# A change to a kernel

A Trainium2 kernel in raw Bass. Each change is traced through the code before it is run; then its result is given, and at the end why.

## The inputs

From the reference program:

~~~python
D_MODEL = 2048
BATCH = 1
SEQ = 256
DEPTH = 1
CHUNK = 64
MEM_LEN = 256
MIX = D_MODEL
EPS = 1e-6
NEG = -1e30
MLA_HEADS = 6
MLA_NOPE = 128
MLA_ROPE = 64
MLA_V = 128
MLA_Q_RANK = 512
MLA_KV_RANK = 256
ROPE_THETA = 10000.0
Q_BLOCK = 128
SSM_INNER = 768
SSM_HEAD_DIM = 64
SSM_HEADS = SSM_INNER // SSM_HEAD_DIM
SSM_GROUPS = 2
SSM_STATE = 128
SSM_CONV = 4
SSM_CONV_DIM = SSM_INNER + 2 * SSM_GROUPS * SSM_STATE
SWA_HEADS = 8
SWA_KV_HEADS = 2
SWA_HEAD_DIM = 64
SWA_WINDOW = 128
SWA_WINDOW_CHUNKS = SWA_WINDOW // CHUNK
X_HEADS = 4
X_HEAD_DIM = 128
D_FF = 5632
FFN_CONV = 3
MLA_COLS = MLA_Q_RANK + MLA_KV_RANK + MLA_ROPE
SSM_COLS = SSM_INNER + SSM_CONV_DIM + SSM_HEADS
SWA_COLS = (SWA_HEADS + 2 * SWA_KV_HEADS) * SWA_HEAD_DIM
IN_COLS = MLA_COLS + SSM_COLS + SWA_COLS
OUT_COLS = MLA_HEADS * MLA_V + SSM_INNER + SWA_HEADS * SWA_HEAD_DIM
kernel_name = "hybrid_mla_ssd_swa_stream_encoder"
~~~

The reference program's inputs, by name, type and shape:

~~~text
x: float32 [1, 256, 2048]
mem: float32 [1, 256, 2048]
positions: int32 [1, 256]
norm_mix: float32 [1, 2048]
w_in: float32 [1, 2048, 3660]
mla_q_norm: float32 [1, 512]
mla_w_uq: float32 [1, 512, 1152]
mla_kv_norm: float32 [1, 256]
mla_w_ukv: float32 [1, 256, 1536]
mla_out_norm: float32 [1, 768]
ssm_conv_w: float32 [1, 4, 1280]
ssm_conv_b: float32 [1, 1280]
ssm_dt_bias: float32 [1, 12]
ssm_a_log: float32 [1, 12]
ssm_d: float32 [1, 12]
ssm_norm: float32 [1, 768]
swa_sinks: float32 [1, 8]
swa_out_norm: float32 [1, 512]
w_out: float32 [1, 2048, 2048]
norm_cross: float32 [1, 2048]
norm_mem: float32 [1, 2048]
cross_wq: float32 [1, 2048, 512]
cross_wkv: float32 [1, 2048, 1024]
cross_wo: float32 [1, 512, 2048]
norm_ffn: float32 [1, 2048]
ffn_w_up: float32 [1, 2048, 11264]
ffn_conv_w: float32 [1, 3, 11264]
ffn_conv_b: float32 [1, 11264]
ffn_w_down: float32 [1, 5632, 2048]
norm_final: float32 [2048]
~~~

## The kernel

This version passes the check below. Parts that the changes do not touch are left out, as marked.

~~~python
from contextlib import ExitStack
import numpy as np
import concourse.bass as bass
from concourse import mybir
F32, F32R, I32 = mybir.dt.float32, mybir.dt.float32r, mybir.dt.int32
ALU, ACT, AX = mybir.AluOpType, mybir.ActivationFunctionType, mybir.AxisListType
P = 128
T = 256
TT = T // P
D = 2048
KD = D // P
M = 256
EPS = 1e-6
NEG = -1e30
FF = 5632
FT = FF // P
RING = 3
CH = 2048
MLA_H, NOPE, ROPE, VD = 6, 128, 64, 128
SSM_H = 12
SWA_H, SWA_D = 8, 64
X_H, X_D = 4, 128
COL_KR, COL_Z, COL_XBC, COL_DT, COL_Q = 768, 832, 1600, 2880, 2892
N_XK, N_XV, N_CQ, N_KRDT, N_XBC, N_QKV, N_ZA, N_U, N_ZB, N_OUT, N_WQ, N_WO, N_FFN = 0, 4, 8, 14, 15, 25, 31, 34, 38, 41, 57, 61, 65
GROUP = 12
GROUPS = FT // 4
V_MIX, V_CROSS, V_FFN, V_CQ, V_CKV, V_MLA, V_SSM, V_SWA, V_CB = 0, 16, 32, 48, 52, 54, 60, 66, 70
V_ROWS_A = 80
V_CW = V_ROWS_A
V_FW = V_CW + 40
# ... lines 31 to 33 left out
C_ID, C_ONE, C_MLA, C_SWA, C_CAUSAL, C_INV, C_SGN = 0, 128, 256, 640, 1024, 1408, 1409
C_ALL = 1410
A_MLA, A_X = SWA_H, SWA_H + MLA_H
# ... lines 37 to 42 left out
        for t, (lo, nk) in enumerate(((0, P), (P, T))):
# ... lines 44 to 56 left out
def products(n):
    extra = {N_U: 3, N_U + 1: 3, N_U + 2: 6, N_U + 3: 1}
    return n + 1 + sum(v for m, v in extra.items() if m <= n)
class Signal:
    def __init__(self, sem):
        self.sem, self.n = sem, 0
class Engine:
    def __init__(self, eng):
        self.eng, self.last = eng, None
    def mark(self, ins, signal):
        ins.then_inc(signal.sem, 1)
        signal.n = signal.n + 1
        self.last = signal
    def settle(self):
        self.eng.wait_ge(self.last.sem, self.last.n)
def encoder(nc, x, mem, positions, norm_mix, w_in, mla_q_norm, mla_w_uq, mla_kv_norm, mla_w_ukv, mla_out_norm,
# ... lines 73 to 76 left out
    with ctx:
# ... lines 78 to 80 left out
        def S(name):
            if name not in signals:
                signals[name] = Signal(ctx.enter_context(nc.semaphore(name)))
            return signals[name]
        raw = sb("raw", [P, RING, CH])
        hi = sb("hi", [P, RING, CH], F32R)
        lo = sb("lo", [P, RING, CH], F32R)
        uh = sb("uh", [P, KD, T], F32R)
        ul = sb("ul", [P, KD, T], F32R)
        ch = sb("ch", [P, 6, T], F32R)
        cl = sb("cl", [P, 6, T], F32R)
        tab = sb("tab", [P, C_ALL])
        vecs = sb("vecs", [P, V_ALL])
        small = sb("small", [P, 112])
        arena = sb("arena", [P, 20400])
        bank = [ctx.enter_context(nc.psum_tensor(f"bank{i}", [P, 512], F32)) for i in range(8)]
        ident, ones = tab[:, C_ID:C_ID + P], tab[:, C_ONE:C_ONE + P]
# ... lines 98 to 112 left out
        convraw, convacc = at(4096, RING, T), at(4864, RING, T)
# ... lines 114 to 134 left out
        mems, xs, junk = at(2560, TT, D), at(6656, TT, D), at(10752, D)
# ... lines 136 to 139 left out
        junk_v = at(15104, D)
        mem_diag, x_diag = at(17152, TT, P), at(17408, TT, P)
        mem_scale = at(17664, T)
        hres = at(2048 + 14000, TT, D)
        hwork = at(6144, TT, D)
        hjunk = at(2048, 4, 512)
# ... lines 146 to 148 left out
        gfin = at(13568, D)
        hf_diag, hf_scale = at(12800, TT, P), at(15616, T)
        s_ss, s_var, s_std, s_r, s_t = 0, 2, 4, 6, 8
        s_dcol, s_sink, s_nsink = 10, 16, 24
        s_cols = 32
        s_dall = 96
        stat = sb("stat", [P, 2, 8])
        pick = sb("pick", [SSM_H, SSM_H], F32R)
        acum_h = sb("acum_h", [SSM_H, T], F32R)
        acum_l = sb("acum_l", [SSM_H, T], F32R)
        mem_r = sb("mem_r", [P, TT])
        mixed = sb("mixed", [P, 4, 6])
# ... lines 161 to 166 stand in the diff
            def raw_free(n):
                sp.wait_ge(S("lo_ready").sem, n - RING + 1)
            def load(n, src, shape, slot=None, off=0):
                slot = n % RING if slot is None else slot
                size = int(np.prod(shape))
                dst = raw[:, slot, off:off + size]
                if len(shape) == 2:
                    dst = dst.rearrange("p (a b) -> p a b", b=shape[1])
                    sp.dma_start(dst, src).then_inc(S(f"raw_landed{slot}").sem, 16)
                else:
                    dst = dst.rearrange("p (a b c) -> p a b c", b=shape[1], c=shape[2])
                    sp.dma_start(dst, src).then_inc(S(f"raw_landed{slot}").sem, 16)
            def rows(w):
                return w[0].rearrange("(k p) c -> p k c", p=P)
            for q in range(4):
                sp.dma_start(mems[:, :, q * 512:(q + 1) * 512],
                             mem[0].rearrange("(t p) d -> p t d", p=P)[:, :, q * 512:(q + 1) * 512]).then_inc(S(f"mem_landed{q}").sem, 16)
                if q % 2:
                    half = q // 2
                    sp.dma_start(raw[:, 0, half * CH // 2:(half + 1) * CH // 2].rearrange("p (a b) -> p a b", b=P),
                                 rows(cross_wkv)[:, half * KD // 2:(half + 1) * KD // 2, 0:P]).then_inc(
                                     S("raw_landed0" if half else "first_landed").sem, 16)
            for q in range(4):
                sp.wait_ge(S(f"mem_landed{q}").sem, 16)
# ... lines 191 to 195 left out
            sp.dma_start(tab[:, 2 * P:], table[:, 2 * P:]).then_inc(vectors, 16)
            at_row = 0
            for v, n in ((norm_mix, 16), (norm_cross, 16), (norm_ffn, 16), (mla_q_norm, 4),
                         (mla_kv_norm, 2), (mla_out_norm, 6), (ssm_norm, 6), (swa_out_norm, 4), (ssm_conv_b, 10)):
                sp.dma_start(vrows[at_row:at_row + n, 0, :], v.rearrange("l (r c) -> (l r) c", c=P)).then_inc(vectors, 16)
                at_row += n
            sp.dma_start(vrows[0:40, 1, :], ssm_conv_w[0].rearrange("k (r c) -> (k r) c", c=P)).then_inc(vectors, 16)
            for k in range(3):
                sp.dma_start(vrows[0:2 * FT, 2 + k, :], ffn_conv_w[0, k].rearrange("(r c) -> r c", c=P)).then_inc(vectors, 16)
            sp.dma_start(vrows[0:2 * FT, 5, :], ffn_conv_b[0].rearrange("(r c) -> r c", c=P)).then_inc(vectors, 16)
            for t in range(TT):
                sp.dma_start(xs[:, t, :], x[0, t * P:(t + 1) * P, :]).then_inc(S("x_landed").sem, 16)
            sp.dma_start(posi.bitcast(I32), positions[0].partition_broadcast(P)).then_inc(S("pos_landed").sem, 16)
            sp.dma_start(small[:, s_dall:s_dall + SSM_H], ssm_d[0].partition_broadcast(P)).then_inc(S("params_landed").sem, 16)
            sp.dma_start(small[:, s_sink:s_sink + SWA_H], swa_sinks[0].partition_broadcast(P)).then_inc(S("params_landed").sem, 16)
            sp.dma_start(row12[:, 0:1], ssm_dt_bias.rearrange("l h -> h l")).then_inc(S("params_landed").sem, 16)
            sp.dma_start(row12[:, 1:2], ssm_a_log.rearrange("l h -> h l")).then_inc(S("params_landed").sem, 16)
# ... lines 213 to 215 left out
            def load_columns(first, count, w, col):
                v = rows(w)
                with sp.Fori(0, count // RING) as i:
                    for s in range(RING):
                        n = first + s
                        sp.wait_ge(S("lo_ready").sem, i * RING + (n - RING + 1))
                        load(n, v[:, :, bass.ds(i * (RING * P) + (col + s * P), P)], (KD, P))
                for s in range(count // RING * RING, count):
                    raw_free(first + s)
                    load(first + s, v[:, :, col + s * P:col + (s + 1) * P], (KD, P))
            load_columns(N_CQ, 6, w_in, 0)
            raw_free(N_KRDT)
            slot = raw[:, N_KRDT % RING, :].rearrange("p (k c) -> p k c", c=P)
            for lo_, hi_, col in ((0, ROPE, COL_KR), (ROPE, ROPE + SSM_H, COL_DT)):
                sp.dma_start(slot[:, :, lo_:hi_], rows(w_in)[:, :, col:col + hi_ - lo_]).then_inc(
                    S(f"raw_landed{N_KRDT % RING}").sem, 16)
# ... lines 232 to 236 left out
            def load4(n, parts):
                raw_free(n)
                off = 0
                for src, k, h, e in parts:
                    dst = raw[:, n % RING, off:off + k * h * e].rearrange("p (k h e) -> p k h e", h=h, e=e)
                    for kt in range(k):
                        sp.dma_start(dst[:, kt], src[:, kt]).then_inc(S(f"raw_landed{n % RING}").sem, 16)
# ... lines 244 to 249 left out
            for m, (g, cb) in enumerate(OUT_CHUNKS):
                raw_free(N_OUT + m)
                load(N_OUT + m, rows(w_out)[:, 4 * g:4 * g + 4, cb * 512:(cb + 1) * 512], (4, 512))
                if m == 2:
                    sp.wait_ge(S("out_done").sem, A_X)
                    for t in range(TT):
                        sp.dma_start(hres[:, t, :], x[0, t * P:(t + 1) * P, :]).then_inc(S("residual_landed").sem, 16)
# ... lines 257 to 260 left out
                raw_free(N_WO + cb)
                load(N_WO + cb, rows(cross_wo)[:, :, cb * 512:(cb + 1) * 512], (4, 512))
            sp.wait_ge(S("mix_added").sem, 24)
            sp.dma_start(gfin[:, :], norm_final.partition_broadcast(P)).then_inc(S("gfin_landed").sem, 16)
            with sp.Fori(0, GROUPS) as i:
                for c in range(GROUP):
                    n = N_FFN + c
                    sp.wait_ge(S("lo_ready").sem, i * GROUP + (n - RING + 1))
                    if c < 8:
                        col = (c % 2) * FF + (c // 2) * P
                        load(n, rows(ffn_w_up)[:, :, bass.ds(i * (4 * P) + col, P)], (KD, P))
# ... lines 272 to 283 stand in the diff
        def _(act):
            a = Engine(act)
            def split(n, i=None, per=GROUP):
                act.wait_ge(S(f"raw_landed{n % RING}").sem, landed_at(n, i, per))
                if i is not None or n >= RING:
# ... lines 289 to 294 stand in the diff
            def block_squares(name, added, cb, first):
                for t in range(TT):
                    act.wait_ge(S(added).sem, first + t)
                    if cb >= 2:
                        a.settle()
                    a.mark(act.activation(hjunk[:, (TT * cb + t) % 4, :], hres[:, t, cb * 512:(cb + 1) * 512], ACT.Square,
                                          accum_out=parts[:, t, cb:cb + 1]), S(f"{name}_parts"))
            def mixed_root(name, c0, c1):
                act.wait_ge(S(f"{name}_var").sem, 1)
                a.mark(act.activation(mixed[:, 1, c0:c1], mixed[:, 0, c0:c1], ACT.Sqrt), S(f"{name}_std"))
            def mixer_hi(name, src, n, dst_h, g_col):
                a.settle()
                for k in range(n):
                    a.mark(act.activation(dst_h[:, k, :], src[:, k, :], ACT.Copy,
                                          scale=vecs[:, g_col + k:g_col + k + 1]), S(f"{name}_hi"))
            def token_hi(name, g, g_col, b):
                act.wait_ge(S(f"{name}_turned").sem, g + 1)
                for k in (2 * g, 2 * g + 1):
                    a.mark(act.activation(uh[:, k, :], bank[b][:, (k % 2) * T:(k % 2 + 1) * T], ACT.Copy,
                                          scale=vecs[:, g_col + k:g_col + k + 1]), S(f"{name}_hi"))
            def squares(name, src, sq, n):
                a.settle()
                a.mark(act.activation(sq[:, 0:n * T], src.rearrange("p a b -> p (a b)"), ACT.Square), S(f"{name}_sq"))
            def root(name, tmp):
                act.wait_ge(S(f"{name}_var").sem, 1)
                a.mark(act.activation(tmp[:, 1, :], tmp[:, 0, :], ACT.Sqrt), S(f"{name}_std"))
            def feature_hi(name, src, n, dst_h, g_col):
                act.wait_ge(S(f"{name}_scaled").sem, 1)
                for k in range(n):
                    a.mark(act.activation(dst_h[:, k, :], src[:, k, :], ACT.Copy,
                                          scale=vecs[:, g_col + k:g_col + k + 1]), S(f"{name}_hi"))
            def attend_exp(j):
                act.wait_ge(S("negmax_ready").sem, j + 1)
                st = stat[:, j % 2, :]
                if j < A_MLA:
                    for t in range(TT):
                        act.activation(st[:, 4 + t:5 + t], small[:, s_sink + j:s_sink + j + 1], ACT.Exp, bias=st[:, t:t + 1])
                for t in range(TT):
                    c0, c1 = span(j, t)
                    ins = act.activation(ssb[:, j % 2, c0:c1], ssb[:, j % 2, c0:c1], ACT.Exp,
                                         bias=st[:, t:t + 1], accum_out=st[:, 2 + t:3 + t])
                a.mark(ins, S("exp_done"))
            def attend_turned(j):
# ... lines 338 to 341 left out
                a.mark(act.copy(pts[:, j % 2, 0:w], bank[5 + j % 2][:, 0:w]), S("probsT_copied"))
            def attend_out(pair):
                act.wait_ge(S("out_done").sem, 2 * pair + 2)
                if pair < A_MLA // 2:
                    ins = act.copy(o_swa[:, pair, :], bank[7][:, 0:T])
                elif pair < A_X // 2:
                    k = 2 * pair - A_MLA
                    ins = act.copy(o_mla[:, k:k + 2, :], bank[7][:, :].rearrange("p (a b) -> p a b", b=T))
                else:
                    k = 2 * pair - A_X
                    ins = act.copy(ch[:, k:k + 2, :], bank[7][:, :].rearrange("p (a b) -> p a b", b=T))
                a.mark(ins, S("out_copied"))
            def wait_product(n):
                act.wait_ge(S("products_done").sem, products(n))
            def take(n, b, dst):
                wait_product(n)
                a.mark(act.copy(dst, bank[b][:, 0:T]), S("tile_taken"))
# ... lines 359 to 386 left out
            for n in range(N_XV, N_XV + 4):
                if n > N_XV:
                    for g in (2 * (n - N_XV) - 2, 2 * (n - N_XV) - 1):
                        act.wait_ge(S("products_done").sem, products(n - 1))
# ... lines 391 to 410 left out
            def conv_first(n):
                c = n - N_XBC
                wait_product(n)
                if c >= RING:
                    act.wait_ge(S("xbc_ready").sem, c - RING + 1)
                a.mark(act.activation(convacc[:, n % RING, :], bank[n % 3][:, 0:T], ACT.Identity,
                                      scale=vecs[:, V_CW + 30 + c:V_CW + 31 + c], bias=vecs[:, V_CB + c:V_CB + c + 1]), S("conv_first"))
# ... lines 418 to 472 left out
            def take_u(n):
                first = products(n - 1)
# ... lines 475 to 477 left out
                for m, dst in enumerate(dsts):
                    act.wait_ge(S("products_done").sem, first + m + 1)
# ... lines 480 to 502 left out
            act.wait_ge(S("products_done").sem, products(N_OUT - 1))
            mixer_hi("mla", o_mla, 6, uh[:, 10:16, :], V_MLA)
            for n in range(N_OUT + 1, N_OUT + 16):
                cb, step_ = (n - N_OUT - 4) // 3, (n - N_OUT - 4) % 3
                if n == N_OUT + 4:
                    act.wait_ge(S("products_done").sem, products(n - 1))
# ... lines 509 to 517 left out
                if cb >= 1 and step_ == 0:
                    block_squares("hx", "mix_added", cb - 1, 9 + 4 * cb - 2)
# ... lines 520 to 523 left out
            block_squares("hx", "mix_added", 3, 23)
            for g in (6, 7):
                token_hi("hx", g, V_CROSS, hx_bank(g))
            token_root("hx")
# ... lines 528 to 543 left out
            for n in range(N_WO, N_WO + 4):
# ... lines 545 to 549 left out
                if cb >= 1:
                    block_squares("hf", "cross_added", cb - 1, TT * cb - 1)
            for g in (4, 5):
                token_hi("hf", g, V_FFN, g)
            block_squares("hf", "cross_added", 3, 7)
            for g in (6, 7):
                token_hi("hf", g, V_FFN, g)
            token_root("hf")
            def ffn_group(i, last=False):
                def at_turn(v, per):
                    return i * per + v
                def gated_hi(k):
                    act.wait_ge(S("prod_ready").sem, at_turn(k + 1 + 4, 4))
                    a.mark(act.copy(ch[:, k, :], prod[:, :]), S("gated_hi"))
                def first_tap(c):
                    s, v, k = c % 4, c % 2, c // 2
                    act.wait_ge(S("fconv_raw").sem, at_turn(c + 3, 8))
                    act.wait_ge(S("prod_ready").sem, at_turn(k + 3, 4))
                    tile = at_turn(v * FT + k, 4)
                    a.mark(act.activation(cacc[:, s, :], craw[:, s, :], ACT.Identity,
                                          scale=vecs[:, bass.ds(tile + (V_FW + 2 * 2 * FT), 1)],
                                          bias=vecs[:, bass.ds(tile + V_FB, 1)]), S("fconv_first"))
                    if v == 1:
                        act.wait_ge(S("fconv_done").sem, at_turn(2 * k + 1, 8))
                        a.mark(act.activation(sil[:, :], cacc[:, s - 1, :], ACT.Silu), S("silu_ready"))
                    elif k > 0:
                        gated_hi(k - 1)
                for c in range(GROUP):
# ... lines 578 to 597 stand in the diff
            step = S("vector_step")
            def go(ins, signal=None):
                d.mark(ins, signal or step)
                d.settle()
            def split(n, i=None, per=GROUP):
                v = n + 1
                dve.wait_ge(S("hi_ready").sem, v if i is None else i * per + v)
                if i is not None or n >= RING:
                    before = products(n - RING)
# ... lines 607 to 612 stand in the diff
                go(dve.tensor_scalar(t, t, -0.5, 1.5, ALU.mult, ALU.add))
                go(dve.tensor_tensor(r, r, t, ALU.mult), last)
            def token_rsqrt(name, last=None):
                v, sd = small[:, s_var:s_var + 2], small[:, s_std:s_std + 2]
                r, t_ = small[:, s_r:s_r + 2], small[:, s_t:s_t + 2]
                go(dve.tensor_scalar(v, small[:, s_ss:s_ss + 2], 1.0 / D, EPS, ALU.mult, ALU.add), S(f"{name}_var"))
                dve.wait_ge(S(f"{name}_std").sem, 1)
                go(dve.reciprocal(r, sd))
                newton(r, v, t_, last)
            def tile_squares(name, src):
                go(dve.tensor_tensor_reduce(junk_v, src[:, 1, :], src[:, 1, :], 1.0, 0.0, ALU.mult, ALU.add,
                                            small[:, s_ss + 1:s_ss + 2]))
                dve.wait_ge(S(f"{name}_ss").sem, 1)
            def sum_parts(name):
                dve.wait_ge(S(f"{name}_parts").sem, 8)
                go(dve.tensor_reduce(small[:, s_ss:s_ss + 2], parts[:, :, :], AX.X, ALU.add))
            def diagonal(name, diag):
                for t in range(TT):
                    d.mark(dve.tensor_scalar(diag[:, t, :], ident, small[:, s_r + t:s_r + t + 1], None, ALU.mult), S(f"{name}_diagonal"))
            def token_lo(name, g, g_col, b):
                dve.wait_ge(S(f"{name}_hi").sem, 2 * g + 2)
                for k in (2 * g, 2 * g + 1):
                    d.mark(dve.scalar_tensor_tensor(out=ul[:, k, :], in0=bank[b][:, (k % 2) * T:(k % 2 + 1) * T],
                                                    scalar=vecs[:, g_col + k:g_col + k + 1], in1=uh[:, k, :].bitcast(F32),
                                                    op0=ALU.mult, op1=ALU.subtract), S(f"{name}_lo"))
            def feature_var(name, b, tmp, dim):
                dve.wait_ge(S(f"{name}_ss").sem, 1)
                go(dve.tensor_scalar(tmp[:, 0, :], bank[b][:, 0:T], 1.0 / dim, EPS, ALU.mult, ALU.add), S(f"{name}_var"))
            def feature_scale(name, src, n, tmp):
                dve.wait_ge(S(f"{name}_std").sem, 1)
                go(dve.reciprocal(tmp[:, 1, :], tmp[:, 1, :]))
                newton(tmp[:, 1, :], tmp[:, 0, :], tmp[:, 2, :])
                go(dve.tensor_tensor(src, src, tmp[:, 1, :].unsqueeze(1).to_broadcast([P, n, T]), ALU.mult), S(f"{name}_scaled"))
            def feature_lo(name, src, n, dst_h, dst_l, g_col):
                dve.wait_ge(S(f"{name}_hi").sem, n)
                for k in range(n):
                    d.mark(dve.scalar_tensor_tensor(out=dst_l[:, k, :], in0=src[:, k, :], scalar=vecs[:, g_col + k:g_col + k + 1],
                                                    in1=dst_h[:, k, :].bitcast(F32), op0=ALU.mult, op1=ALU.subtract), S(f"{name}_lo"))
            def attend_mask(j):
# ... lines 652 to 656 left out
                if j < A_X:
                    col, scale = (C_SWA, SWA_D ** -0.5) if j < A_MLA else (C_MLA, (NOPE + ROPE) ** -0.5)
                    go(dve.scalar_tensor_tensor(out=s[:, 0:w], in0=b[:, 0:w], scalar=scale, in1=tab[:, col:col + w],
                                                op0=ALU.mult, op1=ALU.add), S("scores_taken"))
                else:
                    for t in range(TT):
                        ins = dve.tensor_scalar(s[:, t * T:(t + 1) * T], b[:, t * T:(t + 1) * T], small[:, s_t + t:s_t + t + 1], None, ALU.mult)
                        d.mark(ins, S("scores_taken") if t == 1 else step)
                    d.settle()
                for t in range(TT):
                    c0, c1 = span(j, t)
                    ins = dve.tensor_reduce(st[:, t:t + 1], s[:, c0:c1], AX.X, ALU.max, negate=True)
                    d.mark(ins, S("negmax_ready") if j >= A_MLA and t == 1 else step)
                if j < A_MLA:
                    d.settle()
                    d.mark(dve.tensor_scalar(st[:, 0:2], st[:, 0:2], small[:, s_nsink + j:s_nsink + j + 1], None, ALU.min), S("negmax_ready"))
# ... lines 673 to 690 left out
            dve.wait_ge(S("hi_ready").sem, 1)
# ... lines 692 to 704 left out
            def take_key(n):
                dve.wait_ge(S("products_done").sem, products(n))
# ... lines 707 to 739 left out
            for n in range(N_XV, N_XV + 4):
                if n > N_XV:
                    for g in (2 * (n - N_XV) - 2, 2 * (n - N_XV) - 1):
                        dve.wait_ge(S("products_done").sem, products(n - 1))
# ... lines 744 to 748 left out
            dve.wait_ge(S("products_done").sem, products(N_XV + 3))
# ... lines 750 to 854 left out
            def take_vm(t):
                dve.wait_ge(S("products_done").sem, products(N_U + 2) + t + 1)
# ... lines 857 to 888 left out
            def mixed_rsqrt(name, groups):
# ... lines 890 to 895 left out
                v, sd, r_, t_ = (mixed[:, k, groups[0][0]:groups[-1][0] + 2] for k in range(4))
                go(dve.reciprocal(r_, sd))
                newton(r_, v, t_)
            def add_mixed(n, pair, cb, c):
                dve.wait_ge(S("products_done").sem, products(n))
# ... lines 901 to 934 left out
            def add_bank(b, t, cb, signal):
                d.mark(dve.tensor_tensor(hres[:, t, cb * 512:(cb + 1) * 512], hres[:, t, cb * 512:(cb + 1) * 512], bank[b][:, :],
                                         ALU.add), signal)
# ... lines 938 to 942 left out
            sum_parts("hx")
            token_rsqrt("hx")
            go(dve.tensor_scalar(small[:, s_t:s_t + 2], small[:, s_r:s_r + 2], X_D ** -0.5, None, ALU.mult))
# ... lines 946 to 953 left out
            def cross_lo(k):
                dve.wait_ge(S("out_copied").sem, A_X // 2 + k + 1)
                d.mark(dve.tensor_tensor(cl[:, 2 * k:2 * k + 2, :], bank[7][:, :].rearrange("p (a b) -> p a b", b=T),
                                         ch[:, 2 * k:2 * k + 2, :].bitcast(F32), ALU.subtract), S("cross_lo"))
# ... lines 958 to 963 left out
            for n in range(N_WO, N_WO + 4):
# ... lines 965 to 969 left out
                dve.wait_ge(S("products_done").sem, products(n))
                for t in range(TT):
                    add_bank(2 * cb + t, t, cb, S("cross_added"))
            for g in range(4, 8):
                token_lo("hf", g, V_FFN, g)
            sum_parts("hf")
            token_rsqrt("hf")
            diagonal("hf", hf_diag)
            split(N_FFN + 2)
# ... lines 979 to 982 left out
            def ffn_group(i, first=False, last=False):
                def at_turn(v, per):
                    return i * per + v
                def filter_rest(c):
                    s, v, k = c % 4, c % 2, c // 2
                    dve.wait_ge(S("fconv_first").sem, at_turn(c + 1, 8))
                    d.settle()
                    for tap in (1, 2):
                        col = at_turn(v * FT + k + (V_FW + (2 - tap) * 2 * FT), 4)
                        go(dve.scalar_tensor_tensor(out=cacc[:, s, tap:T], in0=craw[:, s, 0:T - tap], scalar=vecs[:, bass.ds(col, 1)],
                                                    in1=cacc[:, s, tap:T], op0=ALU.mult, op1=ALU.add),
                           S("fconv_done") if tap == 2 else None)
                    if v == 1:
                        dve.wait_ge(S("silu_ready").sem, at_turn(k + 1, 4))
                        go(dve.tensor_tensor(prod[:, :], sil[:, :], cacc[:, s, :], ALU.mult), S("prod_ready"))
                for c in range(GROUP):
                    n = N_FFN + c
                    if c == 8:
                        filter_rest(7)
# ... lines 1002 to 1024 stand in the diff
            per = {S("lo_ready"): GROUP, S("fconv_done"): 8, S("prod_ready"): 4, S("gated_lo"): 4, S("ffn_added"): 8,
                   S("fconv_raw"): 8, step: 8}
            start = {s: s.n for s in per}
            start[S("prod_ready")], start[S("fconv_raw")] = 4, 2
            for s in per:
                s.n = start[s]
            ffn_group(0, first=True)
            start[S("lo_ready")] -= 1
            with dve.Fori(1, GROUPS - 1) as i:
                for s in per:
                    s.n = i * per[s] + start[s]
                ffn_group(i)
            for s in per:
# ... lines 1038 to 1048 stand in the diff
            def ready(n, i=None, per=0):
                pe.wait_ge(S("lo_ready").sem, n + 1 if i is None else i * per + n + 1)
            def three(dst, wh, wl, xh, xl, start, stop, stationary_x=False):
                if stationary_x:
                    pe.matmul(dst, xh, wh, start=start, stop=False)
                    pe.matmul(dst, xh, wl, start=False, stop=False)
                    return pe.matmul(dst, xl, wh, start=False, stop=stop)
                pe.matmul(dst, wh, xh, start=start, stop=False)
                pe.matmul(dst, wh, xl, start=False, stop=False)
                return pe.matmul(dst, wl, xh, start=False, stop=stop)
            def tile_product(n, b, cols=P, mid=None, lo_signal=None, ks=(0, KD)):
                s = n % RING
                for k in range(*ks):
# ... lines 1062 to 1065 left out
                    last = three(bank[b][0:cols, 0:T], hi[:, s, k * P:k * P + cols], lo[:, s, k * P:k * P + cols],
                                 uh[:, k, :], ul[:, k, :], k == 0, k == KD - 1)
                if ks[1] == KD:
                    last.then_inc(done, 1)
            def row_product(n, xh, xl, k0, b0, start, stop, signal=True, ks=range(4), mid=None):
                s = n % RING
                for t in range(TT):
                    if t == 1 and mid:
                        mid()
                    for k in ks:
                        last = three(bank[b0 + t][:, :], hi[:, s, k * 512:(k + 1) * 512], lo[:, s, k * 512:(k + 1) * 512],
                                     xh[:, k0 + k, t * P:(t + 1) * P], xl[:, k0 + k, t * P:(t + 1) * P],
                                     start and k == ks[0], stop and k == ks[-1], stationary_x=True)
                if signal:
# ... lines 1080 to 1086 left out
            def turn_block(name, added, cb, count, bank_of):
                pe.wait_ge(S(added).sem, count)
                for g in (2 * cb, 2 * cb + 1):
                    for k in (2 * g, 2 * g + 1):
                        for t in range(TT):
                            o = (k % 2) * T + t * P
                            last = pe.transpose(bank[bank_of(g)][:, o:o + P], hres[:, t, k * P:(k + 1) * P], ident)
# ... lines 1094 to 1101 left out
            def spread_scale(name, diag, b):
                pe.wait_ge(S(f"{name}_diagonal").sem, TT)
                for t in range(TT):
                    last = pe.matmul(bank[b][:, t * P:(t + 1) * P], ones, diag[:, t, :], start=True, stop=True)
                last.then_inc(S(f"{name}_spread").sem, 1)
            def token_sums(name, sq, n, col):
                for t in range(TT):
                    for k in range(n):
                        last = pe.matmul(bank[0][:, col + t:col + t + 1], sq[:, k * T + t * P:k * T + (t + 1) * P], ones[:, 0:1],
# ... lines 1111 to 1275 left out
            def latent_values(t, s):
                for b, c0, c1 in ((3 + 2 * t, 0, 512), (4 + 2 * t, 512, 768)):
                    for k in range(2):
                        o = k * MLA_H * VD
                        last = three(bank[b][:, 0:c1 - c0], hi[:, s, o + c0:o + c1], lo[:, s, o + c0:o + c1],
                                     ch[:, 4 + k, t * P:(t + 1) * P], cl[:, 4 + k, t * P:(t + 1) * P], k == 0, k == 1,
                                     stationary_x=True)
# ... lines 1283 to 1356 left out
            for cb in range(4):
                n = N_OUT + cb
                ready(n)
# ... lines 1360 to 1362 left out
                row_product(n, ch, cl, 0, 2 * ((cb + 1) % 4), True, True, mid=mids[cb])
            for cb in range(4):
                n = N_OUT + 4 + 3 * cb
                mla_b, ssm_b = 2 * ((2 * cb + 1) % 4), 2 * ((2 * cb + 2) % 4)
                ready(n)
# ... lines 1368 to 1370 left out
                row_product(n, uh, ul, 10, mla_b, True, False)
                if cb > 0:
                    turn_block("hx", "mix_added", cb - 1, 8 + 4 * cb, hx_bank)
                ready(n + 1)
                row_product(n + 1, uh, ul, 14, mla_b, False, True, signal=False, ks=(0, 1))
# ... lines 1376 to 1380 left out
                row_product(n + 1, ch, cl, -2, ssm_b, True, False, ks=(2, 3))
                ready(n + 2)
                row_product(n + 2, ch, cl, 2, ssm_b, False, True)
            ready(N_WQ)
            pe.wait_ge(S("hx_lo").sem, 12)
            tile_product(N_WQ, WQ_BANKS[0], ks=(0, 12))
            turn_block("hx", "mix_added", 3, 24, hx_bank)
            ready(N_WQ + 1)
            tile_product(N_WQ + 1, WQ_BANKS[1], ks=(0, 12))
            pe.wait_ge(S("hx_lo").sem, 16)
            tile_product(N_WQ, WQ_BANKS[0], ks=(12, 16))
            tile_product(N_WQ + 1, WQ_BANKS[1], ks=(12, 16))
            for n in (N_WQ + 2, N_WQ + 3):
                ready(n)
# ... lines 1395 to 1405 left out
            ready(N_WO)
            row_product(N_WO, ch, cl, 0, 0, True, False, signal=False, ks=range(2))
            both(turn_probs, A_X // 2 + 1)
            ready(N_WO + 1)
            row_product(N_WO + 1, ch, cl, 0, 2, True, False, signal=False, ks=range(2))
            both(head_out, A_X // 2 + 1)
            pe.wait_ge(S("cross_lo").sem, 2)
            for cb in (0, 1):
                row_product(N_WO + cb, ch, cl, 0, 2 * cb, False, True, ks=range(2, 4))
            def turn_hf(cb):
                turn_block("hf", "cross_added", cb, TT * cb + TT, lambda g: g)
            for cb in (2, 3):
# ... lines 1418 to 1424 stand in the diff
                        ready(N_FFN)
                        pe.wait_ge(S("hf_lo").sem, 8)
                        tile_product(N_FFN, 0, ks=(0, 8))
                        turn_hf(3)
                        pe.wait_ge(S("hf_lo").sem, 12)
                        tile_product(N_FFN, 0, ks=(8, 12))
                        ready(N_FFN + 1)
                        tile_product(N_FFN + 1, 1, ks=(0, 12))
                        pe.wait_ge(S("hf_lo").sem, 16)
                        tile_product(N_FFN, 0, ks=(12, KD))
                        spread_scale("hf", hf_diag, 3)
                        tile_product(N_FFN + 1, 1, ks=(12, KD))
                    if first and c < 2:
                        continue
# ... lines 1439 to 1444 stand in the diff
                    row_product(N_FFN + c, ch, cl, 0, FFN_BANKS[c - 8], True, False, signal=False, ks=range(3))
                pe.wait_ge(S("gated_lo").sem, i * 4 + 4)
                for c in (8, 9):
                    row_product(N_FFN + c, ch, cl, 0, FFN_BANKS[c - 8], False, True, ks=range(3, 4))
                for c in (10, 11):
                    ready(N_FFN + c, i, GROUP)
                    if c == 11:
# ... lines 1452 to 1462 stand in the diff
TAKEN_XBC = 7
TAKEN_U = TAKEN_XBC + 16 + 3
N_SSD = 27
N_PAIR = 33
def z_bank(n):
    return n % 3 if n < N_U else (n - N_ZB + 1) % 3
def hx_bank(g):
    return (4, 5, 0, 1)[g % 4]
def pair_of(n):
    if N_PAIR <= n < N_PAIR + A_MLA // 2:
# ... lines 1473 to 1487 left out
def kernel(**inputs):
# ... lines 1489 to 1500 left out
    args.append(nc.dram_tensor("out_0_dram", (1, T, D), F32, kind="ExternalOutput").ap())
# ... lines 1502 to 1504 left out
~~~

## The check

Each version is built for the chip and then run in the instruction-level simulator with its race detector on. The run must end, and the outputs must be finite and agree with the reference within bounds. A version can fail by a data race, a semaphore race, a deadlock, NaN or inf, wrong values, a read of memory that it has not written, or a refusal by the build. The simulator fills memory that was never written with NaN and refuses most reads of bytes that still belong to an earlier tile. The race detector takes semaphore waits and drains, with what follows from them, as order. Queue order serves between TensorE's matmuls and transposes, except in the row-tile case below; on another engine it does not order a compute instruction's write after an earlier compute instruction's read, whatever the distance. It also counts as data races, when nothing orders them, two engines on one PSUM bank and 32-partition quadrant, reads included; two matmuls from different row tiles of one tiling mode into one bank and quadrant; and two Pool instructions in which different Q7 cores both read or both write the same 16 partitions, the cores being counted from each operand's start partition. A wait on an engine's compute instruction covers its earlier compute instructions. Most reads of SBUF or PSUM bytes last written under another tensor's name are refused, padding included.

## Change 1, to the kernel above

~~~diff
--- before.py
+++ after.py
@@ -161,6 +161,8 @@
         parts = sb("parts", [P, TT, 4])
         row12 = sb("row12", [SSM_H, 4])
         assert arena.shape[1] >= 18176 + 768 + 256
+        last_hi = uh[:, 0:8, :].rearrange("p a b -> p (a b)")
+        last_lo_ = uh[:, 8:16, :].rearrange("p a b -> p (a b)")
         block = ctx.enter_context(nc.Block())
         @block.sync
         def _(sp):
@@ -272,12 +274,12 @@
                     else:
                         cb = c - 8
                         load(n, rows(ffn_w_down)[:, bass.ds(i * 4, 4), cb * 512:(cb + 1) * 512], (4, 512))
-            for cb in range(4):
-                for t in range(TT):
-                    sp.wait_ge(S(f"out_ready{t}").sem, cb + 1)
-                    sp.dma_start(out[0, t * P:(t + 1) * P, cb * 512:(cb + 1) * 512],
-                                 hwork[:, t, cb * 512:(cb + 1) * 512]).then_inc(S("out_stored").sem, 16)
-            sp.wait_ge(S("out_stored").sem, 16 * TT * 4)
+            for t in range(TT):
+                for half in range(2):
+                    sp.wait_ge(S(f"out_ready{t}").sem, 2 * half + 2)
+                    cols = slice(half * 1024, (half + 1) * 1024)
+                    sp.dma_start(out[0, t * P:(t + 1) * P, cols], hwork[:, t, cols]).then_inc(S("out_stored").sem, 16)
+            sp.wait_ge(S("out_stored").sem, 16 * TT * 2)
         def landed_at(n, i, per):
             return landed(n) if i is None else i * (16 * per // RING) + landed(n)
         @block.scalar
@@ -289,6 +291,18 @@
                     before = products(n - RING)
                     act.wait_ge(S("products_done").sem, before if i is None else i * per + before)
                 a.mark(act.copy(hi[:, n % RING, :], raw[:, n % RING, :]), S("hi_ready"))
+            def last_split(n, i):
+                act.wait_ge(S(f"raw_landed{n % RING}").sem, landed_at(n, i, GROUP))
+                act.wait_ge(S("products_done").sem, i * GROUP + products(N_FFN + 7))
+                a.mark(act.copy(last_hi, raw[:, n % RING, :]), S("hi_ready"))
+            def last_squares(t, cb):
+                act.wait_ge(S("last_added").sem, 4 * t + cb + 1)
+                a.settle()
+                a.mark(act.activation(hjunk[:, (4 * t + cb) % 4, :], hres[:, t, cb * 512:(cb + 1) * 512], ACT.Square,
+                                      accum_out=parts[:, t, cb:cb + 1]), S(f"final_parts{t}"))
+            def last_root(t):
+                act.wait_ge(S(f"final_var{t}").sem, 1)
+                a.mark(act.activation(small[:, s_std + t:s_std + t + 1], small[:, s_var + t:s_var + t + 1], ACT.Sqrt), S(f"final_std{t}"))
             def token_root(name):
                 act.wait_ge(S(f"{name}_var").sem, 1)
                 a.mark(act.activation(small[:, s_std:s_std + 2], small[:, s_var:s_var + 2], ACT.Sqrt), S(f"{name}_std"))
@@ -578,20 +592,24 @@
                     if c == 8:
                         first_tap(7)
                         gated_hi(3)
-                    if not (last and c >= GROUP - 2):
+                    if last and c == GROUP - 3:
+                        last_split(N_FFN + GROUP - 1, i)
+                    elif not (last and c >= GROUP - 2):
                         split(N_FFN + c + 2, i, GROUP)
                     if 0 < c < 8:
                         first_tap(c - 1)
             with act.Fori(0, GROUPS - 1) as i:
                 ffn_group(i)
             ffn_group(GROUPS - 1, True)
-            for cb in range(4):
-                block_squares("final", "ffn_added", cb, 8 * (GROUPS - 1) + TT * cb + 1)
-            token_root("final")
-            act.wait_ge(S("final_r").sem, 1)
-            for cb in range(4):
+            a.mark(act.activation(small[:, 110:111], ones[:, 0:1], ACT.Sqrt), S("root_loaded"))
+            for t in range(TT):
+                for cb in range(4):
+                    last_squares(t, cb)
+                last_root(t)
+            act.wait_ge(S("final_r1").sem, 1)
+            for cb in (1, 3):
                 c = slice(cb * 512, (cb + 1) * 512)
-                a.mark(act.activation(hwork[:, 0, c], hwork[:, 0, c], ACT.Copy, scale=small[:, s_r:s_r + 1]), S("out_ready0"))
+                a.mark(act.activation(hwork[:, 1, c], hwork[:, 1, c], ACT.Copy, scale=small[:, s_r + 1:s_r + 2]), S("out_ready1"))
         @block.vector
         def _(dve):
             d = Engine(dve)
@@ -607,6 +625,10 @@
                     dve.wait_ge(S("products_done").sem, before if i is None else i * per + before)
                 d.mark(dve.tensor_tensor(lo[:, n % RING, :], raw[:, n % RING, :], hi[:, n % RING, :].bitcast(F32), ALU.subtract),
                        S("lo_ready"))
+            def last_lo(n, i):
+                dve.wait_ge(S("hi_ready").sem, i * GROUP + n + 1)
+                dve.wait_ge(S("products_done").sem, i * GROUP + products(N_FFN + 7))
+                d.mark(dve.tensor_tensor(last_lo_, raw[:, n % RING, :], last_hi.bitcast(F32), ALU.subtract), S("lo_ready"))
             def newton(r, v, t, last=None):
                 go(dve.tensor_tensor(t, r, r, ALU.mult))
                 go(dve.tensor_tensor(t, t, v, ALU.mult))
@@ -1002,23 +1024,20 @@
                         gated_lo(3, at_turn)
                     if c in (3, 5, 7):
                         gated_lo((c - 3) // 2, at_turn)
-                    if not (last and c >= GROUP - 2) and not (first and c == 0):
+                    if last and c == GROUP - 3:
+                        last_lo(n + 2, i)
+                    elif not (last and c >= GROUP - 2) and not (first and c == 0):
                         split(n + 2, i, GROUP)
                     if c < 8:
                         dve.wait_ge(S("products_done").sem, at_turn(products(n), GROUP))
                         d.mark(dve.tensor_tensor(craw[:, c % 4, :], bank[c % 2][:, 0:T], hf_scale, ALU.mult), S("fconv_raw"))
                     if 0 < c < 8:
                         filter_rest(c - 1)
-                    if c >= 9:
+                    if c >= 9 and not last:
                         for cb in ((c - 9,) if c < 11 else (2, 3)):
                             dve.wait_ge(S("products_done").sem, at_turn(products(N_FFN + 8 + cb), GROUP))
                             for t in range(TT):
                                 add_bank(FFN_BANKS[cb] + t, t, cb, S("ffn_added"))
-                            if last:
-                                d.settle()
-                                for t in range(TT):
-                                    cols = slice(cb * 512, (cb + 1) * 512)
-                                    d.mark(dve.tensor_tensor(hwork[:, t, cols], hres[:, t, cols], gfin[:, cols], ALU.mult), step)
             def gated_lo(k, at_turn):
                 dve.wait_ge(S("gated_hi").sem, at_turn(k + 1, 4))
                 d.mark(dve.tensor_tensor(cl[:, k, :], prod[:, :], ch[:, k, :].bitcast(F32), ALU.subtract), S("gated_lo"))
@@ -1038,11 +1057,30 @@
                 s.n = start[s] + per[s] * (GROUPS - 1)
             dve.wait_ge(S("gfin_landed").sem, 16)
             ffn_group(GROUPS - 1, last=True)
-            sum_parts("final")
-            token_rsqrt("final", S("final_r"))
-            for cb in range(4):
-                c = slice(cb * 512, (cb + 1) * 512)
-                d.mark(dve.tensor_scalar(hwork[:, 1, c], hwork[:, 1, c], small[:, s_r + 1:s_r + 2], None, ALU.mult), S("out_ready1"))
+            def last_rsqrt(t):
+                ss, v, sd, r, t_ = (small[:, s + t:s + t + 1] for s in (s_ss, s_var, s_std, s_r, s_t))
+                dve.wait_ge(S(f"final_parts{t}").sem, 4)
+                go(dve.tensor_reduce(ss, parts[:, t, :], AX.X, ALU.add))
+                go(dve.tensor_scalar(v, ss, 1.0 / D, EPS, ALU.mult, ALU.add), S(f"final_var{t}"))
+                dve.wait_ge(S(f"final_std{t}").sem, 1)
+                go(dve.reciprocal(r, sd))
+                newton(r, v, t_, S(f"final_r{t}"))
+            def last_scale(t, cbs):
+                for cb in cbs:
+                    c = slice(cb * 512, (cb + 1) * 512)
+                    d.mark(dve.tensor_scalar(hwork[:, t, c], hwork[:, t, c], small[:, s_r + t:s_r + t + 1], None, ALU.mult), S(f"out_ready{t}"))
+            for t in range(TT):
+                for cb in range(4):
+                    dve.wait_ge(S("last_done").sem, 4 * t + cb + 1)
+                    cols = slice(cb * 512, (cb + 1) * 512)
+                    add_bank(LAST_BANKS[t][cb], t, cb, S("last_added"))
+                    d.settle()
+                    d.mark(dve.tensor_tensor(hwork[:, t, cols], hres[:, t, cols], gfin[:, cols], ALU.mult), step)
+                    if (t, cb) == (1, 0):
+                        last_rsqrt(0)
+                        last_scale(0, range(4))
+            last_rsqrt(1)
+            last_scale(1, (0, 2))
         @block.tensor
         def _(pe):
             done = S("products_done").sem
@@ -1418,7 +1456,19 @@
                 ready(N_WO + cb)
                 row_product(N_WO + cb, ch, cl, 0, 2 * cb, True, True, mid=lambda: turn_hf(cb - 2))
             turn_hf(2)
-            def ffn_group(i, first=False):
+            def last_blocks(i, t, cb, ks, signal):
+                n = N_FFN + 8 + cb
+                s = n % RING
+                if t == 0:
+                    ready(n, i, GROUP)
+                for k in ks:
+                    cols = slice(k * 512, (k + 1) * 512)
+                    wh, wl = (last_hi[:, cols], last_lo_[:, cols]) if cb == 3 else (hi[:, s, cols], lo[:, s, cols])
+                    last_ = three(bank[LAST_BANKS[t][cb]][:, :], wh, wl, ch[:, k, t * P:(t + 1) * P], cl[:, k, t * P:(t + 1) * P],
+                                  k == 0, k == 3, stationary_x=True)
+                if signal:
+                    last_.then_inc(S("last_done").sem, 1)
+            def ffn_group(i, first=False, last=False):
                 for c in range(8):
                     n = N_FFN + c
                     if first and c == 0:
@@ -1439,6 +1489,17 @@
                     ready(n, i, GROUP)
                     pe.wait_ge(S("fconv_raw").sem, i * 8 + (c + 1))
                     tile_product(n, c % 2)
+                if last:
+                    pe.wait_ge(S("gated_lo").sem, i * 4 + 3)
+                    for cb in range(3):
+                        last_blocks(i, 0, cb, range(3), False)
+                    pe.wait_ge(S("gated_lo").sem, i * 4 + 4)
+                    for cb in range(3):
+                        last_blocks(i, 0, cb, range(3, 4), True)
+                    last_blocks(i, 0, 3, range(4), True)
+                    for cb in range(4):
+                        last_blocks(i, 1, cb, range(4), True)
+                    return
                 for c in (8, 9):
                     pe.wait_ge(S("gated_lo").sem, i * 4 + 3)
                     ready(N_FFN + c, i, GROUP)
@@ -1452,11 +1513,13 @@
                         pe.wait_ge(S("ffn_added").sem, i * 8 + 2)
                     row_product(N_FFN + c, ch, cl, 0, FFN_BANKS[c - 8], True, True)
             ffn_group(0, True)
-            with pe.Fori(1, GROUPS) as i:
+            with pe.Fori(1, GROUPS - 1) as i:
                 ffn_group(i)
+            ffn_group(GROUPS - 1, last=True)
 KEY_BANKS = (0, 1, 2, 7)
 X_BANKS = (1, 3, 6, 7, 0, 1, 3, 6)
 FFN_BANKS = (2, 4, 6, 2)
+LAST_BANKS = ((2, 3, 4, 5), (6, 7, 0, 1))
 WQ_BANKS = (2, 7, 0, 1)
 OUT_CHUNKS = [(3, cb) for cb in range(4)] + [(g, cb) for cb in range(4) for g in range(3)]
 N_VECTORS = 16 * (1 + 9 + 1 + 3 + 1)
~~~

### Trace

1. The diff, hunk by hunk.
 - Views `last_hi` = `uh[:, 0:8, :]` and `last_lo_` = `uh[:, 8:16, :]`, each [128, 2048] F32R, no new space.
 - SP stores: four stores of [128, 1024], waits on `out_ready{t}` at 2 and 4, final `out_stored` at 64.
 - ACT helpers `last_split`, `last_squares`, `last_root`; signals `final_parts{t}`, `final_var{t}`, `final_std{t}`.
 - ACT loop and tail: c == 9 of the last group uses `last_split`; a Sqrt into `small[:, 110:111]`; scaling of `hwork[:, 1]` blocks 1 and 3 with `out_ready1`.
 - DVE `last_lo`; its call at c == 9; `c >= 9 and not last` drops the last adds.
 - DVE tail: `last_rsqrt`, `last_scale`, adds from `LAST_BANKS`; `last_done`, `last_added`, `out_ready0/1`.
 - PE `last_blocks`, the `last` branch, Fori shortened to GROUPS - 1, `LAST_BANKS = ((2,3,4,5),(6,7,0,1))`.

2. Does `last_split` overwrite `uh` while PE reads it? GROUPS = 44 // 4 = 11, so i = 10. `products(N_FFN + 7)` = 72 + 1 + 13 = 86, and the wait is for 120 + 86 = 206. That is the increment of `tile_product` for c = 7, the last reader of `uh`. ACT and DVE both wait for it before writing. DVE's old reads of `uh` in `token_lo` precede `hf_lo`, which PE waited on before those products. The overwrite closes on that chain. The reader uses the same tensor name, so ownership is unchanged, and 8 * 256 = 2048 matches `raw[:, slot, :]`.

3. Raw data for chunk 76 (c = 11), slot 76 % 3 = 1. SP waits for `lo_ready` 120 + 74, which is the lo of chunk 73, the slot's previous tenant; that lo waited for its hi. `last_split` waits for the landing and marks `hi_ready`; `last_lo` waits for 120 + 77. Its mark is the increment `ready(76, 10, 12)` needs. The split of chunk 75 waits for products(72), which the c = 7 tile product still supplies. No printed wait in the last group needs `products_done` from c >= 8, so dropping those increments strands nothing printed. The hi/lo slots 1, 2, 0 hold chunks 73, 74, 75 and no later split replaces them.

4. DVE counters around Fori. At the start, `lo_ready` is 68; group 0 gives 11 more, 79. `start` becomes 67, and 12 + 67 = 79. Before the last group it is 67 + 120 = 187, and the real count is 79 + 9 * 12 = 187. `ffn_added` has no last-group increments, and no printed wait afterwards wants them. `step` continues in Python from the count after the last group, so later settles ask for real values.

5. PE banks. Does t = 0 overwrite banks 2 to 5 before group 9's adds have read them? PE waits for `gated_lo` at 43. The third `gated_lo` of group 10 is issued on DVE after all of group 9's `add_bank` calls, and a wait covers the earlier ones. The same holds for 6 and 7. Banks 0 and 1 were last read by `craw` at c = 6 and 7; `gated_lo` 44 comes at c = 8, after both. Each bank holds one group with `k == 0` as start and `k == 3` as stop. Interleaving cb 0, 1, 2 over k 0..2 and then k 3 leaves the groups in separate banks, so no bits are cleared across groups. Each output is 512 fp32, one bank.

6. `last_done` rises in the order t = 0 cb 0..3, then t = 1 cb 0..3, and DVE waits for 4t + cb + 1. PE's three orderings agree: cb 0, 1, 2 at k 3, then cb 3. While DVE reads bank 2, PE writes only banks that have not yet been signalled. No conflict.

7. DVE tail at (t, cb) = (1, 0): `last_rsqrt(0)` waits for `final_parts0` at 4. ACT supplies it after `last_added` 1..4, all already marked by DVE. `final_var0` then lets ACT run `last_root(0)`, which stands before `last_squares(1, 0)` on ACT, and `final_std0` returns. No cycle. For t = 1, `final_parts1` needs `last_added` 8, marked at (1, 3). The same chain closes.

8. Same-engine hazards. `add_bank` is settled before `hwork` is computed from `hres`. The `hwork` products are marked on `step`; `last_rsqrt` starts with a `go` on `step`, whose settle covers every one before `last_scale` rewrites them. `last_squares` settles before reusing `hjunk`. The Sqrt on `ones` writes column 110, inside 112 and beyond `s_dall` + 12 = 108; nothing printed reads it. The unseen lines could name that column, but no printed access does.

9. Output of t = 0. `last_scale(0, range(4))` marks `out_ready0` four times, all from DVE, in column order 0, 1, 2, 3. SP waits for 2 and reads columns 0:1024, then 4 and reads 1024:2048. Those counts identify the blocks.

10. Output of t = 1. Who supplies `out_ready1`? DVE: `last_scale(1, (0, 2))`, two increments, blocks 0 then 2. ACT: `for cb in (1, 3)`, two increments, blocks 1 then 3, once `final_r1` is at 1. Both engines start from that same point and nothing orders their later work. SP waits with `2 * half + 2` = 2 and stores `hwork[:, 1, 0:1024]`, which is blocks 0 and 1.
 The value 2 can be reached by DVE 0 + ACT 1 (intended), DVE 0 + DVE 2, or ACT 1 + ACT 3. With DVE 0 + DVE 2, block 1 may still be being rewritten by ACT as the DMA reads it. Does another wait cover it? Before this wait SP has only the `out_ready0` waits and the first two stores, and those concern t = 0. DVE does not wait for ACT inside `last_scale(1, ...)`, nor ACT for DVE. The hole stays open.

11. How likely is the bad order in time? The Trainium skill, VectorE page, gives fp32 single-source SBUF operations the 2x mode, while the ScalarE page gives one element per cycle plus a fixed cost. Two 512-column DVE operations may thus end close to ACT's first. The ambiguity of the count does not depend on that timing. The final value 4 needs all four increments, so the second half is sound. Before the change each `out_ready{t}` had one producing engine, so each count had one meaning; that property is lost for t = 1.

12. Weighing. The reuse of `uh`, the bank changes, the counters and the reduction chain close. The fault is the intermediate wait for `out_ready1` at 2 with two unordered producers, which exists on every schedule. The matching data race, the DMA reading block 1 (or block 0) against its writer, is its consequence and sits behind the wait. The forecast is a semaphore race, met at that wait, with a data race on `hwork` as the nearest alternative report.

Verdict before the run: it fails with a semaphore race (chance of passing: 4 in 100).

### Result

The version failed with a semaphore race.

~~~text
SemaphoreRace: SP (I-419) waits for semaphore $119 out_ready1 >= 2, which can be met by DVE (I-3288) (incremented it to 1), DVE (I-3289) (incremented it to 2) and also by Activation (I-1517) (incremented it to 3), Activation (I-1518) (incremented it to 4): on hardware the wait may pass after either.
~~~

## Trying a fix

Step 10 found this fault: SP (I-419) waiting for `out_ready1` ($119) at 2, with DVE I-3288 and I-3289 and Activation I-1517 and I-1518 as unordered producers. A repair must give each producer its own count, with SP waiting on both for each half.

~~~diff
--- before.py
+++ after.py
@@ -277,5 +277,9 @@
             for t in range(TT):
                 for half in range(2):
-                    sp.wait_ge(S(f"out_ready{t}").sem, 2 * half + 2)
+                    if t == 0:
+                        sp.wait_ge(S("out_ready0").sem, 2 * half + 2)
+                    else:
+                        sp.wait_ge(S("out_ready1").sem, half + 1)
+                        sp.wait_ge(S("out_scaled1").sem, half + 1)
                     cols = slice(half * 1024, (half + 1) * 1024)
                     sp.dma_start(out[0, t * P:(t + 1) * P, cols], hwork[:, t, cols]).then_inc(S("out_stored").sem, 16)
@@ -610,5 +614,5 @@
             for cb in (1, 3):
                 c = slice(cb * 512, (cb + 1) * 512)
-                a.mark(act.activation(hwork[:, 1, c], hwork[:, 1, c], ACT.Copy, scale=small[:, s_r + 1:s_r + 2]), S("out_ready1"))
+                a.mark(act.activation(hwork[:, 1, c], hwork[:, 1, c], ACT.Copy, scale=small[:, s_r + 1:s_r + 2]), S("out_scaled1"))
         @block.vector
         def _(dve):
~~~

DVE raises `out_ready1` for blocks 0 and 2, ACT raises `out_scaled1` for 1 and 3, so counts of 1 on both cover the first half and counts of 2 the second. Each later increment follows the counted one on its own engine. The change costs one more semaphore, and the full total in left-out lines is unseen. A second fault in the rewritten tail, hidden behind this wait, is the larger risk; the printed chains show none. Chance of passing: 88 in 100.

The patched version passed the check.

The pass confirms that separate counts for DVE and ACT cure the fault; the version was not run on a chip. The division of the blocks and the half stores stay, at the price of one semaphore and one more wait for each half of t = 1. The text before the diff says "A repair must give each producer its own count", which is too strong: one shared count would also do if the increments for blocks 2 and 3 were both ordered after those for blocks 0 and 1.

## Why change 1 failed

Where each increment adds 1 and the waiter has not yet learned of any of them, as here, a wait for at least a count is safe only if each increment that it did not count is ordered after the wait or after the counted ones; this is settled from the check's tools. Before the change, one engine's order gave that for each `out_ready{t}`. After it, nothing orders ACT's increments of `out_ready1` after DVE's two, or after the wait for 2 that those two can meet. A chip could be harmed too: the Trainium skill's page "Trainium Architecture — The Big Picture" has engines run in parallel, synchronised only through semaphores, so the store could read block 1 before ACT scales it.

The trace in hindsight. The forecast was right; step 10 decided it, with the DVE 0 + DVE 2 case being the order in the message. Steps 4 and 5 hold when recounted. The data race on `hwork` named in step 12 would follow from the same wait, and the patched version passed without one. Steps 2 and 8 lean on left-out lines for other uses of `uh` and of column 110; the patched version keeps both, so their doubts are settled for the check only. Step 11's timing remark is a likelihood, which the message does not test.

To carry over. When work that signals one semaphore is divided between two engines, list the producers of every intermediate wait value and check that the value can only mean the blocks the waiter reads; a full-count wait may be sound where a half-count wait is not.
